# A change to a kernel

A Trainium2 kernel in raw Bass. Each change is traced through the code before it is run; then its result is given, and at the end why.

## The inputs

From the reference program:

~~~python
D_MODEL = 1024
BATCH = 1
SEQ = 1024
DEPTH = 1
DEC_BATCH = 8
DEC_SEQ = 8
PAST_LEN = 4096
PAGE_SIZE = 128
MLA_HEADS = 8
NOPE_DIM = 64
ROPE_DIM = 32
V_DIM = 64
Q_LORA = 384
KV_LORA = 256
MLA_WIDTH = MLA_HEADS * V_DIM
MLA_SCALE = (NOPE_DIM + ROPE_DIM) ** -0.5
ROPE_THETA = 10000.0
Q_BLOCK = 128
CONV_DIM = D_MODEL // 2
CONV_WIDTH = 3
MEM_LEN = 256
X_HEADS = 4
X_HEAD_DIM = 128
X_WIDTH = X_HEADS * X_HEAD_DIM
X_SCALE = X_HEAD_DIM ** -0.5
N_BRANCH = 3
NORM_EPS = 1e-6
DEEPNORM_ALPHA = (2 * DEPTH) ** 0.25
DEEPNORM_BETA = (8 * DEPTH) ** -0.25
NEG_INF = -1e30
SPLIT_SIZES = (Q_LORA, KV_LORA, ROPE_DIM, MLA_WIDTH,
               CONV_DIM, CONV_DIM, CONV_DIM, CONV_DIM,
               X_WIDTH, X_WIDTH, N_BRANCH * D_MODEL)
IN_COLS = int(sum(SPLIT_SIZES))
SPLIT_POINTS = tuple(int(v) for v in np.cumsum(SPLIT_SIZES)[:-1])
kernel_name = "hybrid_mla_shortconv_memxattn_step"
~~~

The reference program's inputs, by name, type and shape:

~~~text
x_prompt: float32 [1, 1024, 1024]
x_sample: float32 [8, 8, 1024]
mem_prompt: float32 [1, 256, 1024]
cache_ckv: float32 [1, 320, 128, 256]
cache_kr: float32 [1, 320, 128, 32]
cache_conv: float32 [1, 8, 2, 512]
cache_mem_k: float32 [1, 8, 256, 4, 128]
cache_mem_v: float32 [1, 8, 256, 4, 128]
page_table: int32 [8, 32]
w_in: float32 [1, 1024, 7328]
q_norm_g: float32 [1, 384]
kv_norm_g: float32 [1, 256]
w_uq: float32 [1, 384, 768]
w_uk: float32 [1, 256, 8, 64]
w_uv: float32 [1, 256, 8, 64]
conv_w: float32 [1, 3, 512]
w_mk: float32 [1, 1024, 512]
w_mv: float32 [1, 1024, 512]
w_p_mla: float32 [1, 512, 1024]
w_p_conv: float32 [1, 512, 1024]
w_p_x: float32 [1, 512, 1024]
w_o: float32 [1, 1024, 1024]
ln_g: float32 [1, 1024]
ln_b: float32 [1, 1024]
~~~

## The kernel

This version passes the check below. Parts that the changes do not touch are left out, as marked.

~~~python
from contextlib import ExitStack
import numpy as np
import concourse.bass as bass
from concourse import mybir
F32 = mybir.dt.float32
F32R = mybir.dt.float32r
I32 = mybir.dt.int32
ALU = mybir.AluOpType
ACT = mybir.ActivationFunctionType
AX = mybir.AxisListType.X
P = 128
BANK = 512
# ... lines 13 to 15 left out
SEQ, DECB, DECS, MEM = 1024, 8, 8, 256
CONV_W = 3
NS = DECB * DECS
T = SEQ + NS
NPT = SEQ // P
NT = NPT + 1
PAST, PAGE = 4096, 128
NPAGES = PAST // PAGE
H, NOPE, ROPE, VD = 8, 64, 32, 64
QK = NOPE + ROPE
HALF = ROPE // 2
QL, KVL = 384, 256
QT, CT = QL // P, KVL // P
MLAW, CONVD, XH, XD = H * VD, D // 2, 4, 128
XW = XH * XD
LAT = QL + KVL + ROPE
# ... lines 32 to 47 left out
PW = T // 4
# ... lines 49 to 53 left out
def f32(ap):
    return ap.bitcast(F32)
class Map:
    def __init__(self, nc, at):
        self.nc, self.at = nc, at
    def __call__(self, name, shape, dt=F32):
        n = 4
        for s in shape[1:]:
            n *= s
        t = self.nc.alloc_sbuf_tensor_at(name, shape, dt, offset=self.at)
        self.at += (n + 31) // 32 * 32
        return t
def project_latents(nc, ps, a, k, at):
# ... lines 67 to 91 left out
    uqh, uql, kvh, kvl = k["uqh"], k["uql"], k["kvh"], k["kvl"]
# ... lines 93 to 99 left out
    tok, kr = k["tok"], k["kr"]
# ... lines 101 to 111 left out
    with ExitStack() as c:
        sem = lambda n: k["sem"]("p1_" + n)
# ... lines 114 to 121 left out
        turned, xh_done, xl_done = sem("turned"), sem("xh_done"), sem("xl_done")
        wh_done, wl_done = sem("wh_done"), sem("wl_done")
        lat_done, squared, kept = sem("lat_done"), sem("squared"), sem("kept")
# ... lines 125 to 129 left out
        def _(sp):
# ... lines 131 to 139 left out
            def t_store(n):
                z, _ = t_set(n)
                kt, pp, cols = t_place(n)
                cols = slice(pp * PW + cols.start, pp * PW + cols.stop)
# ... lines 144 to 146 left out
            def b_store(n):
                blk, part, pp = n // 4, n // 2 % 2, n % 2
                kh, th = ((0, 0), (1, 0), (1, 1))[blk]
                tiles = -((2 * pp + th + 1) * -PW // P)
                sp.wait_ge((xh_done, xl_done)[part], tiles)
# ... lines 152 to 154 left out
            def x_dma(i):
                if i >= 2:
                    sp.wait_ge(turned, i - 1)
# ... lines 158 to 178 left out
            sp.wait_ge(turned, NT)
            sp.dma_start(gq[:, :], a["q_norm_g"][0].rearrange("(t p) -> p t", p=P),
                         allow_slow_non_contiguous=True).then_inc(got, 16)
            sp.dma_start(gkv[:, :], a["kv_norm_g"].broadcast_to([P, KVL])).then_inc(got, 16)
# ... lines 183 to 198 left out
        def _(pe):
            pe.wait_ge(consts, 16)
            def turn(i):
# ... lines 202 to 209 left out
                last.then_inc(turned, 1)
            def latents(i):
# ... lines 212 to 215 left out
                if i >= 2:
                    pe.wait_ge(kept, i - 1)
# ... lines 218 to 248 left out
        def _(act):
            def x_hi(i):
                r = rows(i)
                act.wait_ge(turned, i + 1)
                src = ps[:, 2 * (i % 2):2 * (i % 2) + 2, :].rearrange("p b (j w) -> p (b j) w", w=P)
                nc.scalar.activation(xh[:, :, i * P:i * P + r], src[:, :, 0:r], ACT.Copy).then_inc(xh_done, 1)
            def w_hi(u):
                hi, _, t = halves(u)
                act.wait_ge(w_got[u % RAW], 16 * (u // RAW + 1))
                nc.scalar.activation(hi[:, t, :], wr[:, u % RAW, 0:width(u)], ACT.Copy).then_inc(wh_done, 1)
            def squares(i):
                r = rows(i)
                act.wait_ge(kept, i + 1)
# ... lines 262 to 286 left out
            for j in range(2):
                nc.scalar.activation(kvh[:, j], k["ukv"][:, j], ACT.Copy).then_inc(kv_split, 1)
# ... lines 289 to 301 left out
        def _(dve):
# ... lines 303 to 307 left out
            def x_lo(i):
# ... lines 309 to 312 left out
                dve.tensor_tensor(xl[:, :, tok], src[:, :, 0:r], f32(xh[:, :, tok]), ALU.subtract).then_inc(xl_done, 1)
            def make(n):
                z, again = t_set(n)
                kt, pp, cols = t_place(n)
# ... lines 317 to 327 left out
                dve.tensor_tensor(f[:, 0:2, :], f[:, 1:4:2, :], f[:, 0:2, :], ALU.subtract).then_inc(t_step, 1)
                dve.wait_ge(t_step, 4 * n + 2)
                dve.tensor_tensor(f[:, 3, :], f[:, 3, :], f[:, 0, :], ALU.subtract).then_inc(t_step, 1)
                dve.wait_ge(t_step, 4 * n + 3)
                dve.tensor_tensor(f[:, 2, :], f[:, 2, :], f[:, 3, :], ALU.subtract).then_inc(t_step, 1)
# ... lines 333 to 338 left out
            for i in range(NT):
# ... lines 340 to 342 left out
                dve.tensor_copy(k["tok"][0:r, i, QL:LAT], ps[0:r, b + 1, 0:LAT - QL]).then_inc(kept, 1)
# ... lines 344 to 377 left out
            raw = tok[:, :, QL + KVL:LAT]
            for tt, r in ((slice(0, NPT), P), (slice(NPT, NT), NS)):
                dve.tensor_tensor(krt[0:r, tt], raw[0:r, tt], k["cos"][0:r, tt], ALU.mult)
                dve.tensor_tensor(krs[0:r, tt, 0:HALF], raw[0:r, tt, HALF:ROPE], k["sin"][0:r, tt, 0:HALF], ALU.mult)
                dve.tensor_tensor(krs[0:r, tt, HALF:ROPE], raw[0:r, tt, 0:HALF], k["sin"][0:r, tt, HALF:ROPE],
                                  ALU.mult).then_inc(kr_step, 1)
            dve.wait_ge(kr_step, 2)
            dve.tensor_tensor(kr[:, 0:NPT], krt[:, 0:NPT], krs[:, 0:NPT], ALU.add)
            dve.tensor_tensor(kr[0:NS, NPT], krt[0:NS, NPT], krs[0:NS, NPT], ALU.add)
# ... lines 387 to 390 left out
            dve.tensor_copy(k["cn"][:, :], tok[0:NS, NPT, QL:QL + KVL])
            make(NGR // 2 + 7)
        @block.gpsimd
        def _(pool):
            for u in range(NW):
                hi, lo, t = halves(u)
                pool.wait_ge(wh_done, u + 1)
                mine = slice(0, CUT if u < KT else XW)
                nc.gpsimd.tensor_tensor(lo[:, t, mine], wr[:, u % RAW, mine], f32(hi[:, t, mine]), ALU.subtract
                                        ).then_inc(wl_done, 1)
            pool.wait_ge(lat_done, NT)
            for j in range(2):
                pool.wait_ge(kv_split, j + 1)
                nc.gpsimd.tensor_tensor(kvl[:, j], k["ukv"][:, j], f32(kvh[:, j]), ALU.subtract).then_inc(kv_low, 1)
HEAD_PARTS = (2, 0, 3, 1)
# ... lines 406 to 415 stand in the diff
    k["split"] = qh, ql, kh, kl
    k["split_at"] = k["qkv_at"] + 2 * 4 * 2 * (QT + CT) * P
    assert m.at <= k["top"] - 4 * 3 * P
    order = [NPT] + list(range(NPT))
    LAST = NPT
    with ExitStack() as c:
        sem = lambda n: k["sem"]("p2_" + n)
        out = k["stored"][0]
# ... lines 424 to 437 stand in the diff
                         tok[:, 0:NPT, QL:QL + KVL]).then_inc(out, 16)
            sp.dma_start(a["new_ckv_s"][0].rearrange("b s c -> (b s) c"),
                         tok[0:NS, NPT, QL:QL + KVL]).then_inc(out, 16)
            sp.dma_start(a["new_kr_p"][0, 0].rearrange("(t p) c -> p t c", p=P), kr[:, 0:NPT, :]).then_inc(out, 16)
            sp.dma_start(a["new_kr_s"][0].rearrange("b s c -> (b s) c"), kr[0:NS, NPT, :]).then_inc(out, 16)
            sp.wait_ge(out, 64)
        @block.tensor
        def _(pe):
            def turn(p):
                i = order[p]
# ... lines 448 to 451 left out
                for t in range(QT + CT):
                    at_ = (2 * s, t * P) if t < QT else (2 * s + 1, (t - QT) * P)
                    last = pe.transpose(ps[:, at_[0], at_[1]:at_[1] + r], tok[0:r, i, t * P:(t + 1) * P],
                                        k["ident"][0:r, 0:r])
                if i == NPT:
                    last = pe.transpose(ps[0:ROPE, 2 * s + 1, CT * P:CT * P + r], kr[0:r, i, :], k["ident"][0:r, 0:r])
                last.then_inc(turned, 1)
            def queries(p):
                r, s = rows(order[p]), p % 2
# ... lines 461 to 463 left out
                    pe.wait_ge(q_kept, p)
                for half in range(2):
                    cols = slice(half * 4 * QK, (half + 1) * 4 * QK)
                    for t in range(QT):
                        for n, (x, w) in enumerate(((ch, uqh), (ch, uql), (cl, uqh))):
# ... lines 469 to 510 stand in the diff
                i = order[p]
                r, s = rows(i), p % 2
# ... lines 513 to 525 stand in the diff
            def keep_q(p):
                i = order[p]
                r = rows(i)
                act.wait_ge(q_done, p + 1)
                for half in range(2):
                    cols = slice(half * 4 * QK, (half + 1) * 4 * QK)
# ... lines 532 to 541 stand in the diff
                                     ACT.Copy).then_inc(v_kept, 1)
# ... lines 543 to 565 stand in the diff
                r, s = rows(order[p]), p % 2
# ... lines 567 to 579 stand in the diff
                r = rows(i)
                dve.wait_ge(q_kept, p + 1)
                if p:
                    dve.wait_ge(q_rope, 2 * p)
                qr = (k["q"][:, i, :] if i < NPT else k["q_s"][:, :]).rearrange("p (h n) -> p h n", n=QK)[:, :, NOPE:QK]
                cos = k["cos"][0:r, i, :].unsqueeze(1).broadcast_to([r, H, ROPE])
                sin = k["sin"][0:r, i, :].unsqueeze(1).broadcast_to([r, H, ROPE])
                dve.tensor_tensor(t1[0:r], qr, cos, ALU.mult)
                dve.tensor_tensor(t2[0:r, :, 0:HALF], qr[:, :, HALF:ROPE], sin[:, :, 0:HALF], ALU.mult)
# ... lines 589 to 611 stand in the diff
def prompt_attention(nc, ps, a, k, at):
    m = Map(nc, k["y_at"])
    k["w_mk"] = m("p4_w_mk", [P, KT, XW])
    k["mem"] = Map(nc, k["top"])("p4_mem", [P, MEM // P, D])
    m = Map(nc, at)
    qh, ql, kh, kl = k["split"]
    PR, PT, LAG = 8, 4, 3
    QB = 2 * P
    pr = m("p3_pr", [P, PR, SEQ])
    pt = m("p3_pt", [P, PT, BANK])
    low = m("p3_low", [VD, 2, QB])
    caus_r, id_r = k["caus_r"], k["id_r"]
    nmax, tot, rec = m("p3_nmax", [P, PR]), m("p3_tot", [P, PR]), m("p3_rec", [P, PR])
    assert m.at <= k["split_at"]
    blocks = [(h, j) for h in range(H) for j in BLOCKS]
    NB = len(blocks)
# ... lines 628 to 630 left out
    def turns(g):
        h = g // 4 + 1
        return [("turn", h, part) for part in ((1,), (2, 3), (0,), ())[g % 4]] if g < NB and h < H else []
    PAIRS = [[((0, 0), (0, 1)), ((0, 2), (0, 3))], [((1, 0), (2, 0))], [((2, 1), (2, 2))], [((3, 0), (3, 1))]]
    def pairs(g):
        if not 0 <= g < NB:
            return []
# ... lines 638 to 649 stand in the diff
        h, j = blocks[g]
        both = [(2 * m, 0), (2 * m, 1), (2 * m + 1, 0), (2 * m + 1, 1)]
        return both if m < j else [both[0], both[1], both[3]]
    with ExitStack() as c:
        sem = lambda n: k["sem"]("p3_" + n)
        turned, hi_done, lo_done = sem("turned"), sem("hi_done"), sem("lo_done")
# ... lines 656 to 658 left out
        mem_in, w_mk_in = sem("mem_in"), sem("w_mk_in")
        block = c.enter_context(nc.Block())
        def wait_out(eng, item):
            if item[0] == "turn":
                eng.wait_ge(lo_done, turn_no[item] + 1)
            else:
# ... lines 665 to 673 stand in the diff
        @block.sync
        def _(sp):
            sp.dma_start(k["mem"][:, :, :], a["mem_prompt"][0].rearrange("(t p) d -> p t d", p=P)).then_inc(mem_in, 16)
            sp.dma_start(k["w_mk"][:, :, :], a["w_mk"][0].rearrange("(t p) n -> p t n", p=P)).then_inc(w_mk_in, 16)
            sp.wait_ge(mem_in, 16)
            sp.wait_ge(w_mk_in, 16)
        @block.tensor
        def _(pe):
            def turn(item):
                _, n, part = item
                p = place[item]
                if p >= 2:
# ... lines 686 to 692 stand in the diff
                _, g, m = item
                p = place[item]
                wait_out(pe, ring[p - 2])
                if m == 0:
                    pe.wait_ge(normed, 2 * g + 2)
                for x, (kt, e) in enumerate(members(item)):
                    last = pe.transpose(ps[:, 4 + p % 2, x * P:(x + 1) * P],
                                        pr[:, (2 * g + e) % PR, kt * P:(kt + 1) * P], k["ident"][:, :])
                last.then_inc(turned, 1)
            def scores(n):
                h, i = units[n]
                s, b = h % 2, 2 * (n % 2)
                if h and n % NPT == 0:
                    pe.wait_ge(lo_done, 4 * h - 1)
                elif h and n % NPT == 2:
# ... lines 708 to 710 left out
                q = slice(i * P, (i + 1) * P)
                for ck in range(i // 4 + 1):
                    k0, kn = ck * BANK, min(BANK, (i + 1) * P - ck * BANK)
                    diag = ck == i // 4
                    for j, (x, w) in enumerate(((qh, kh), (qh, kl), (ql, kh))):
# ... lines 716 to 720 left out
            def values(item):
                _, g, m = item
                h, j = blocks[g]
                c = chunk_no[item]
                wait_out(pe, item)
                if m == 0 and g >= 2:
                    pe.wait_ge(y_done, g - 1)
                on = dict(start=(m == 0), stop=(m == j))
                pe.matmul(ps[0:VD, 6 + g % 2, 0:QB], k["v"][:, 2 * m, h, :], pt[:, c % PT, 0:QB], **on)
                q0 = 0 if m < j else P
                last = pe.matmul(ps[VD:2 * VD, 6 + g % 2, q0:QB], k["v"][:, 2 * m + 1, h, :],
                                 pt[:, c % PT, QB:2 * QB - q0], **on)
                last.then_inc(valued, 1)
            behind = []
            for g in range(NB + LAG):
                if g < NB:
# ... lines 737 to 743 stand in the diff
                        turn_probs(item)
# ... lines 745 to 751 stand in the diff
                    behind = pair
            for item in behind:
                values(item)
# ... lines 755 to 761 stand in the diff
                nc.scalar.activation(hi, src, ACT.Copy).then_inc(hi_done, 1)
            def keep(item):
                c = chunk_no[item]
                act.wait_ge(turned, place[item] + 1)
                if c >= PT:
                    act.wait_ge(valued, c - PT + 1)
                src, dst = chunk_ends(item)
                nc.scalar.activation(dst, src, ACT.Copy).then_inc(pt_act, 1)
            def exp(n):
                w, b = (units[n][1] + 1) * P, 2 * (n % 2)
                act.wait_ge(maxed, n + 1)
                if n >= PR:
                    act.wait_ge(turned, block_end[(n - PR) // 2])
# ... lines 775 to 778 left out
            def keep_low(g):
# ... lines 780 to 783 left out
                nc.scalar.activation(low[:, g % 2, q0:QB], ps[VD:2 * VD, 6 + g % 2, q0:QB], ACT.Copy).then_inc(low_done, 1)
            for g in range(NB + LAG + 1):
# ... lines 786 to 799 left out
        def _(dve):
            def lower(item):
                dve.wait_ge(hi_done, turn_no[item] + 1)
                src, hi, lo = turn_ends(item)
                dve.tensor_tensor(lo, src, f32(hi), ALU.subtract).then_inc(lo_done, 1)
            def keep(item):
                c = chunk_no[item]
                dve.wait_ge(turned, place[item] + 1)
# ... lines 808 to 857 left out
G = NPAGES // 4
NG = DECB * G
S, LAG, AHEAD, NAT, NSC, RAWR, IN_FLIGHT = 4, G, 6, G + 11, G + 4, 8, 4
# ... lines 861 to 919 left out
def cross_prompt(nc, ps, a, k, at, e, clear_old):
# ... lines 921 to 926 left out
    kT = m("p4_kT", [P, XH, MEM])
    PR = 4
# ... lines 929 to 940 left out
    with ExitStack() as c:
        sem = lambda n: k["sem"]("p4_" + n)
# ... lines 943 to 946 left out
        turned, kv_done, kv_kept = sem("turned"), sem("kv_done"), sem("kv_kept")
# ... lines 948 to 955 left out
        def _(sp):
            sp.dma_start(e["pages"][:, :], a["page_table"].rearrange("(o b) n -> o (b n)", o=1)
                         .broadcast_to((P, DECB * NPAGES))).then_inc(pages_in, 16)
# ... lines 959 to 970 left out
            sp.wait_ge(q_stored, 16 * 4 * CT)
# ... lines 972 to 979 left out
        def _(pe):
            for t in range(KT):
# ... lines 982 to 984 left out
                if t % 2:
                    last.then_inc(turned, 1)
            def memory(kind, low, chunks):
                for t in chunks:
                    if t % 2 == 0:
                        pe.wait_ge(ml_done, 4 if kind else t // 2 + 1)
                    pe.wait_ge(low, t + 1)
# ... lines 992 to 1033 left out
            def turn_probs(n):
                pair = n // 2
                pe.wait_ge(normed, n + 1)
                if n % 2 == 0 and pair >= 2:
                    pe.wait_ge(pt_done, pair - 1)
# ... lines 1039 to 1042 left out
            def values(f):
                _, h = units[4 * f]
                if f == 0:
                    pe.wait_ge(kv_kept, 4)
                pe.wait_ge(pt_done, 2 * f + 2)
                if f >= 2:
                    pe.wait_ge(y_kept, f - 1)
                for j in range(MT):
                    last = pe.matmul(ps[:, 5 + f % 2, :], mkv[:, 1, j, h * P:(h + 1) * P], pt[:, f % 2, j, :],
                                     start=(j == 0), stop=(j == MT - 1))
                last.then_inc(o_done, 1)
# ... lines 1054 to 1061 left out
        def _(act):
            def mem_high(z):
                act.wait_ge(turned, z + 1)
                nc.scalar.activation(memTh[:, 2 * z:2 * z + 2, :], ps[:, z, :].rearrange("p (t w) -> p t w", w=MEM),
                                     ACT.Copy).then_inc(mh_done, 1)
            def w_high(kind, t):
                nc.scalar.activation(wh[:, kind, t, :], w[kind][:, t, :], ACT.Copy).then_inc(wh_done, 1)
# ... lines 1069 to 1077 left out
            for j in range(MT):
                act.wait_ge(kv_done, MT + j + 1)
                nc.scalar.activation(mkv[:, 1, j, :], ps[:, KV_BANK[1][j], :], ACT.Copy).then_inc(kv_kept, 1)
# ... lines 1081 to 1087 left out
            def keep_probs(pair):
                f = pair // 2
                act.wait_ge(p_turned, 2 * pair + 2)
                if f >= 2:
                    act.wait_ge(o_done, f - 1)
                nc.scalar.activation(pt[:, f % 2, :, pair % 2 * 2 * P:(pair % 2 + 1) * 2 * P],
                                     ps[:, 3 + pair % 2, :].rearrange("p (j w) -> p j w", w=2 * P),
                                     ACT.Copy).then_inc(pt_done, 1)
            def keep_y(f):
                i, h = units[4 * f]
                act.wait_ge(o_done, f + 1)
                nc.scalar.activation(k["y_x"][:, h, i * P:i * P + BANK], ps[:, 5 + f % 2, :], ACT.Copy).then_inc(y_kept, 1)
# ... lines 1100 to 1107 left out
        def _(dve):
            by_seq = lambda x: x.rearrange("p b (h w) -> p h b w", w=DECS)
            def mem_low(z):
                dve.wait_ge(mh_done, z + 1)
                cols = slice(2 * z, 2 * z + 2)
                dve.tensor_tensor(memTl[:, cols, :], ps[:, z, :].rearrange("p (t w) -> p t w", w=MEM),
                                  f32(memTh[:, cols, :]), ALU.subtract).then_inc(ml_done, 1)
            def w_low(t):
                dve.wait_ge(wh_done, t + 1)
                dve.tensor_tensor(wl[:, 0, t, :], w[0][:, t, :], f32(wh[:, 0, t, :]), ALU.subtract).then_inc(wk_low, 1)
# ... lines 1118 to 1172 left out
        def _(pool):
            clear_old()
            for t in range(KT):
                pool.wait_ge(wh_done, KT + t + 1)
                nc.gpsimd.tensor_tensor(wl[:, 1, t, :], w[1][:, t, :], f32(wh[:, 1, t, :]), ALU.subtract).then_inc(wv_low, 1)
# ... lines 1178 to 1183 left out
X_AT = {(T4, 1): 0, (T4, 0): 1, (B22, 1): 2, (B22, 0): 3, (T2, 1): 4, (B21, 0): 5, (B21, 1): 6, (T3, 0): 7,
# ... lines 1185 to 1187 left out
T_ORDER = (T1, T2, T3, T4)
X_BLOCK = 4 * KH * 2 * PW
def load_mem(sp, a, kv, b, done):
    for j, name in enumerate(("cache_mem_k", "cache_mem_v")):
        sp.dma_start(kv[:, j], a[name][0, b].rearrange("(t p) h d -> p t (h d)", p=P)).then_inc(done, 16)
def load_x(sp, k, late, blk, part):
    sp.dma_start(f32(late["x"][blk][part][:, :, :]), k["x_kept"][blk][part]).then_inc(late["x_in"][blk], 16)
def split_high(nc, act, e, n):
    blk = T_ORDER[n]
    hi, lo = e["x"][blk]
    act.wait_ge(e["x_in"][blk], e["x_all"][blk])
    nc.scalar.activation(hi[:, :, :], f32(lo[:, :, :]), ACT.Copy).then_inc(e["t_high"], 1)
def split_low(dve, e, n):
    hi, lo = e["x"][T_ORDER[n]]
    dve.wait_ge(e["t_high"], n + 1)
    dve.tensor_tensor(lo[:, :, :], f32(lo[:, :, :]), f32(hi[:, :, :]), ALU.subtract).then_inc(e["t_low"], 1)
def late_space(nc, k, e, at, dec_at):
# ... lines 1205 to 1217 left out
    x_in = [k["sem"](f"p7_x_in{z}") for z in range(3)]
# ... lines 1219 to 1221 left out
    def x_free(blk, part):
        lo = x_at + X_AT[blk, part] * X_BLOCK
# ... lines 1224 to 1229 left out
def decode_attention(nc, ps, a, k, at, e, late, clear_old):
    R = H * DECS
    HK = BANK // 2
    NB = KVL // 32
# ... lines 1234 to 1236 left out
    kT, rT = e["kT"], e["rT"]
# ... lines 1238 to 1253 left out
    with ExitStack() as c:
        sem = lambda n: k["sem"]("p5_" + n)
# ... lines 1256 to 1265 left out
        item = lambda b, g: b * (G + 1) + g
# ... lines 1267 to 1289 left out
        def _(pe):
# ... lines 1291 to 1304 left out
            def scores(n, part):
                b, new = n // G, n % G == G - S
                x = key_slot(n)
                cols = lambda i, f: ps[f * R:(f + 1) * R, i, 0:S * 64].rearrange("p (x w a) -> p x a w", x=S, a=2)
# ... lines 1309 to 1341 left out
            def values(n):
                b, g = n // G, n % G
                pe.wait_ge(pt_done, n // 2 + 1)
                to, held = acc(b), probs_at(n - n % 2)[1]
                if g == 0:
                    pe.wait_ge(side_kept, b + 1)
                    if 0 < b < DECB - 1:
                        pe.wait_ge(o_normed, b)
                    pe.matmul(ps[0:R, to, 0:KVL], ptn[:, b % 2, :], k["cn"][:, :], start=True, stop=False)
                for f in range(2):
                    for e in range(2):
                        last = pe.matmul(ps[e * R:(e + 1) * R, to, 0:KVL], held[:, n % 2, f, e * R:(e + 1) * R],
                                         raw_c[:, n % NAT, 2 * e + f, :], start=(g == 0 and f == 0 and e == 1),
                                         stop=(g == G - 1 and f == 1))
                last.then_inc(pv_done, 1)
            def pair(p):
# ... lines 1358 to 1396 left out
        def _(act):
# ... lines 1398 to 1404 left out
            def probs(p):
                bank, held = probs_at(p)
# ... lines 1407 to 1409 left out
                nc.scalar.activation(held.rearrange("p g f w -> p (g f w)"), ps[:, bank, :],
                                     ACT.Copy).then_inc(pt_done, 1)
# ... lines 1412 to 1424 left out
            i, h, bank = k["y_x_rest"]
# ... lines 1426 to 1444 left out
        def _(dve):
            def keys(n):
                if n >= 2 * S:
                    dve.wait_ge(scored, (n - 2 * S) // S + 1)
                turn_key_group(dve, e, n)
                turn_key_group(dve, e, n + 1)
                turn_rotary(dve, e, n).then_inc(keys_done, 1)
# ... lines 1452 to 1489 left out
            def probs(p):
                bank, held = probs_at(p)
# ... lines 1492 to 1679 left out
def cross_decode(nc, ps, a, k, at, e):
# ... lines 1681 to 1686 left out
    R = P // XH
    kv_late = m("p6_kv", [P, DECB - FIRST, 2, MT, XW])
    kT = m("p6_kT", [P, 2, XH, MEM])
# ... lines 1690 to 1701 left out
    with ExitStack() as c:
        sem = lambda n: k["sem"]("p6_" + n)
# ... lines 1704 to 1731 left out
        def _(pe):
            def turn(b):
# ... lines 1734 to 1758 left out
            def values(b):
                pe.wait_ge(pt_done, b + 1)
                if b:
                    pe.wait_ge(o_kept, b)
                for j in range(MT):
                    for h in range(XH):
                        last = pe.matmul(ps[h * R:(h + 1) * R, 6, 0:XD], pt[:, b % 2, j, h * R:(h + 1) * R],
                                         kv(b)[:, 1, j, h * XD:(h + 1) * XD], start=(j == 0), stop=(j == MT - 1),
                                         tile_position=(0, h * R))
                last.then_inc(o_done, 1)
# ... lines 1769 to 1787 left out
        def _(act):
            def keys(b):
                act.wait_ge(k_turned, b + 1)
                if b >= 2:
                    act.wait_ge(scored, b - 1)
                nc.scalar.activation(kT[:, b % 2, 2:4, :].rearrange("p h w -> p (h w)"), ps[:, 2 * (b % 2) + 1, :],
                                     ACT.Copy).then_inc(kt_high, 1)
# ... lines 1795 to 1801 left out
            def keep_probs(b):
# ... lines 1803 to 1805 left out
                nc.scalar.activation(pt[:, b % 2, :, :].rearrange("p j w -> p (j w)"), ps[:, 5, 0:MT * P],
                                     ACT.Copy).then_inc(pt_done, 1)
# ... lines 1808 to 1821 left out
        def _(dve):
            def keys(b):
                dve.wait_ge(k_turned, b + 1)
                if b >= 2:
                    dve.wait_ge(scored, b - 1)
                dve.tensor_copy(kT[:, b % 2, 0:2, :].rearrange("p h w -> p (h w)"), ps[:, 2 * (b % 2), :]
                                ).then_inc(kt_low, 1)
# ... lines 1829 to 1846 left out
            def keep_y(b):
                dve.wait_ge(o_turned, b + 1)
                src = ps[:, 7, 0:P].rearrange("p (h w) -> p h w", w=R)
                dve.tensor_copy(k["y_x"][:, :, SEQ + b * DECS:SEQ + (b + 1) * DECS], src[:, :, 0:DECS]).then_inc(y_kept, 1)
# ... lines 1851 to 1860 left out
def merge(nc, ps, a, k, e):
# ... lines 1862 to 1876 left out
    ring = slabs("p7_ring", ring_at, [P, T])
# ... lines 1878 to 1904 left out
    CHAIN = (0, 1, 0, 2, 0, 1, 0)
    STARTS = (A11, S1, A12)
    def banks(g, chain):
        lo = (2 * (g % 2), 4, 6)[chain]
# ... lines 1909 to 1913 left out
    def cols(ap, half):
# ... lines 1915 to 1921 left out
    with ExitStack() as c:
        sem = lambda n: k["sem"]("p7_" + n)
        w_hi, w_lo = e["w_hi"], e["w_lo"]
        prod_done = sem("prod_done")
        kept = {0: sem("s1_kept"), 1: sem("p5_kept"), 2: sem("u2_kept")}
# ... lines 1927 to 1969 left out
        def _(sp):
            def store_gate(g, o):
# ... lines 1972 to 1978 left out
                sp.dma_start(cols(k["g_kept"][br, d + tile], half), slots[:, s % RST]).then_inc(g_out[s % RST], 16)
# ... lines 1980 to 1982 left out
            def load_gate(p):
# ... lines 1984 to 1988 left out
                if bi < 2:
# ... lines 1990 to 1993 left out
                    sp.dma_start(ring[p % 4][:, :], k["g_kept"][BRANCHES[bi], d]).then_inc(ring_in[p % 4], 16)
# ... lines 1995 to 2045 left out
            sp.dma_start(g_b[:, :], a["ln_g"].broadcast_to([P, D])).then_inc(ln_in, 16)
            sp.dma_start(b_b[:, :], a["ln_b"].broadcast_to([P, D])).then_inc(ln_in, 16)
            for part, half in two:
                sp.dma_start(g_two[part, :], a["ln_g"][:, half].broadcast_to([NS, BANK])).then_inc(ln_in, 16)
                sp.dma_start(b_two[part, :], a["ln_b"][:, half].broadcast_to([NS, BANK])).then_inc(ln_in, 16)
# ... lines 2051 to 2082 left out
        def _(pe):
            def product(g, i):
# ... lines 2085 to 2094 left out
                elif i == S2:
                    pe.wait_ge(kept[0], g + 1)
                elif i == A12 and g:
                    pe.wait_ge(added[0], g)
                elif i == S3:
                    pe.wait_ge(kept[2], g + 1)
                elif i == S4:
                    pe.wait_ge(kept[1], g + 1)
# ... lines 2103 to 2107 left out
                lo = banks(g, CHAIN[i]).start
# ... lines 2109 to 2177 left out
        def _(act):
            def keep(g, i):
                if g:
                    act.wait_ge(added[(0, 1, 2)[i]], g)
                nc.scalar.activation(temp[i][:, :, :], sums(g, CHAIN[i]), ACT.Copy).then_inc(kept[i], 1)
# ... lines 2183 to 2198 left out
            def u_high(bi, j):
# ... lines 2200 to 2208 left out
                nc.scalar.activation(uh[bi % 2][j][:, :], u_src[bi][:, j, :], ACT.Copy).then_inc(uh_done, 1)
            def w_o_high(t):
                act.wait_ge(raw_o_in[t % 2], 16 * (t // 2 + 1))
                act.wait_ge(piece_done, 2 * NP * KT)
                nc.scalar.activation(oh[t][:, :], raw_o[t % 2][:, :], ACT.Copy).then_inc(oh_done, 1)
# ... lines 2214 to 2232 left out
            for p in range(NJ):
# ... lines 2234 to 2237 left out
                if p >= 2 * KT:
# ... lines 2239 to 2241 left out
                    nc.scalar.activation(mh[:, d, :], stage[:, d % 2, :], ACT.Copy).then_inc(mh_done, 1)
# ... lines 2243 to 2256 left out
        def _(dve):
            def add(g, o):
                chain, i, part = ((2, A12, 0), (0, S3, 1), (1, S4, 2))[o]
                dve.wait_ge(prod_done, NPROD * g + i + 1)
                dve.wait_ge(kept[part], g + 1)
# ... lines 2262 to 2330 left out
            def w_o_low(t):
# ... lines 2332 to 2334 left out
                dve.tensor_tensor(ol[t][:, :], raw_o[t % 2][:, :], f32(oh[t][:, :]), ALU.subtract).then_inc(ol_done, 1)
            def m_low(d):
                dve.wait_ge(mh_done, d + 1)
                dve.tensor_tensor(ml[d][:, :], stage[:, d % 2, :], f32(mh[:, d, :]), ALU.subtract).then_inc(ml_done, 1)
# ... lines 2339 to 2436 left out
            for i in range(NT):
# ... lines 2438 to 2464 left out
                dve.scalar_tensor_tensor(out=h, in0=h, scalar=mv[0:r, s, 0:1], in1=g_w[0:r, :],
                                         op0=ALU.subtract, op1=ALU.mult).then_inc(scaled, 1)
# ... lines 2467 to 2469 left out
def hybrid_step(nc, a):
    with ExitStack() as c:
        ps = c.enter_context(nc.psum_tensor("ps", [P, 8, BANK], F32))
        keep = Map(nc, (nc.sbuf_base + 63) // 32 * 32)
        sems = []
        def sem(name):
            sems.append(nc.alloc_semaphore(name=name))
            return sems[-1]
# ... lines 2478 to 2488 left out
        k["q_kept"] = nc.dram_tensor("q_kept", [DECB, 32, KVL // 32, H * DECS], F32).ap()
        small = keep.at
        k |= {"ssq": keep("ssq", [P, NT, 2]), "q_s": keep("q_s", [NS, H * QK]), "qx_s": keep("qx_s", [P, XH, NS])}
# ... lines 2492 to 2494 left out
        k["y_x"], k["y_mla"] = keep("y_x", [P, XH, T]), keep("y_mla", [P, H // 2, T])
        k["tok"] = early("tok", [P, NT, LAT])
        k["low"] = early.at
        k["high"] = keep.at
        k["top"] = TOP - 4 * (QT * H * QK + 2 * CT * H * VD)
        attn = Map(nc, keep.at)
        k["cos"], k["sin"] = attn("cos", [P, NT, ROPE]), attn("sin", [P, NT, ROPE])
        k["cnT"], k["krT"], k["cn"] = attn("cnT", [P, CT, NS]), attn("krT", [ROPE, NS]), attn("cn", [NS, KVL])
        decode_at = attn.at
        k["qx"] = attn("qx", [P, XH, SEQ])
        m = Map(nc, k["top"] - 4 * (3 * P))
        k["causal"] = m("causal", [P, P])
        k["caus_r"], k["id_r"] = m("caus_r", [P, P], F32R), m("id_r", [P, P], F32R)
# ... lines 2508 to 2514 stand in the diff
        old += sems
        k["dec_at"] = cross_at + 64 * 1024
        k["kv_at"], k["keys_at"] = decode_at + DEC_SPACE, decode_at
        k["q_rows_at"] = k["kv_at"] + 4 * KV_EARLY * 2 * (MEM // P) * XW
        early = decode_space(nc, k, k["dec_at"])
        before = len(sems)
# ... lines 2521 to 2528 left out
def tables():
    pos = np.zeros((NT, P), np.float32)
    pos[:NPT] = np.arange(SEQ, dtype=np.float32).reshape(NPT, P)
    pos[NPT, :NS] = np.tile(PAST + np.arange(DECS, dtype=np.float32), DECB)
    freq = np.float32(10000.0) ** (-np.arange(HALF, dtype=np.float32) * np.float32(2.0 / ROPE))
# ... lines 2534 to 2568 left out
~~~

## The check

Each version is built for the chip and then run in the instruction-level simulator with its race detector on. The run must end, and the outputs must be finite and agree with the reference within bounds. A version can fail by a data race, a semaphore race, a deadlock, NaN or inf, wrong values, a read of memory that it has not written, or a refusal by the build. The simulator fills memory that was never written with NaN and refuses most reads of bytes that still belong to an earlier tile.

## Change 1, to the kernel above

~~~diff
--- before.py
+++ after.py
@@ -406,10 +406,13 @@
 def make_qkv(nc, ps, a, k, at):
     uqh, uql, kvh, kvl, kr, tok = k["uqh"], k["uql"], k["kvh"], k["kvl"], k["kr"], k["tok"]
     assert at <= k["qkv_at"] - 4 * (2 * QT * H * QK + 4 * CT * H * VD)
-    m = Map(nc, k["qkv_at"])
-    ch, cl = m("p2_ch", [P, 2, QT + CT, P], F32R), m("p2_cl", [P, 2, QT + CT, P], F32R)
+    ch = Map(nc, at)("p2_ch", [P, 2, QT, P], F32R)
     m = Map(nc, k["qkv_low"])
     t1, t2 = m("p2_t1", [P, H, ROPE]), m("p2_t2", [P, H, ROPE])
+    cl = m("p2_cl", [P, 2, QT, P], F32R)
+    assert m.at <= k["high"]
+    gh, gl = k["gh"], Map(nc, k["qkv_at"])("p2_gl", [P, CT, SEQ], F32R)
+    kT = k["kT"]
     m = Map(nc, k["qkv_at"] + 2 * 4 * 2 * (QT + CT) * P)
     qh, ql = m("p3_qh", [QK, 2, SEQ], F32R), m("p3_ql", [QK, 2, SEQ], F32R)
     kh, kl = m("p3_kh", [QK, 2, SEQ], F32R), m("p3_kl", [QK, 2, SEQ], F32R)
@@ -424,14 +427,21 @@
         turned, ch_done, cl_done = sem("turned"), sem("ch_done"), sem("cl_done")
         q_done, k_done, v_done = sem("q_done"), sem("k_done"), sem("v_done")
         q_kept, k_kept, v_kept = sem("q_kept"), sem("k_kept"), sem("v_kept")
-        q_rope, k_rope = sem("q_rope"), sem("k_rope")
+        q_rope = sem("q_rope")
         h_turned, h_high, h_low = sem("h_turned"), sem("h_high"), sem("h_low")
+        first_high, first_low = sem("first_high"), sem("first_low")
         block = c.enter_context(nc.Block())
         def head_ends(n):
             part = HEAD_PARTS[n]
-            hi, lo = (qh, ql) if part < 2 else (kh, kl)
             cols = slice((part % 2) * BANK, (part % 2 + 1) * BANK)
-            return ps[0:QK, (2, 3, 0, 1)[n], :], hi[:, 0, cols], lo[:, 0, cols]
+            bank = (2, 3, 0, 1)[n]
+            if part < 2:
+                return ps[0:QK, bank, :], [qh[:, 0, cols]], [ql[:, 0, cols]]
+            return (ps[0:ROPE, bank, :], [kh[NOPE:QK, s, cols] for s in range(2)],
+                    [kl[NOPE:QK, s, cols] for s in range(2)])
+        def key_ends(u):
+            cols = slice(u // 4 * BANK, (u // 4 + 1) * BANK)
+            return kT[:, u % 4, cols], kh[0:NOPE, 0, cols], kl[0:NOPE, 0, cols]
         @block.sync
         def _(sp):
             sp.dma_start(a["new_ckv_p"][0, 0].rearrange("(t p) c -> p t c", p=P),
@@ -469,42 +479,55 @@
                             last = pe.matmul(ps[0:r, 4 + half, 0:4 * QK], x[:, s, t, 0:r], w[:, t, cols],
                                              start=(t == 0 and n == 0), stop=(t == QT - 1 and n == 2))
                 last.then_inc(q_done, 1)
-            def latent_part(p, j, done, kept):
+            def values(p):
                 if p > 1:
-                    pe.wait_ge(kept, p - 1)
+                    pe.wait_ge(v_kept, p - 1)
+                tokens = slice((p - 1) * P, p * P)
                 for t in range(CT):
-                    for n, (x, w) in enumerate(((ch, kvh), (ch, kvl), (cl, kvh))):
-                        last = pe.matmul(ps[:, 6 + j, :], x[:, p % 2, QT + t, :], w[:, j, t, :],
+                    for n, (x, w) in enumerate(((gh, kvh), (gh, kvl), (gl, kvh))):
+                        last = pe.matmul(ps[:, 7, :], x[:, t, tokens], w[:, 1, t, :],
                                          start=(t == 0 and n == 0), stop=(t == CT - 1 and n == 2))
-                last.then_inc(done, 1)
+                last.then_inc(v_done, 1)
+            def keys(u):
+                if u:
+                    pe.wait_ge(k_kept, u)
+                if u == 1 or u == 5:
+                    pe.wait_ge(first_low, u // 4 + 1)
+                tokens = slice(u // 4 * BANK, (u // 4 + 1) * BANK)
+                pair = slice(u % 4 * P, (u % 4 + 1) * P)
+                for t in range(CT):
+                    for n, (w, x) in enumerate(((kvh, gh), (kvl, gh), (kvh, gl))):
+                        last = pe.matmul(ps[:, 6, :], w[:, 0, t, pair], x[:, t, tokens],
+                                         start=(t == 0 and n == 0), stop=(t == CT - 1 and n == 2))
+                last.then_inc(k_done, 1)
             def head_turn(n):
                 part = HEAD_PARTS[n]
                 tiles = range(part % 2 * 4, part % 2 * 4 + 4)
                 if part < 2:
                     pe.wait_ge(q_rope, 2 * (tiles[-1] + 2))
-                else:
-                    pe.wait_ge(k_rope, tiles[-1] + 1)
-                    pe.wait_ge(k_kept, tiles[-1] + 1)
                 for x, i in enumerate(tiles):
-                    src = k["q"][:, i, 0:QK] if part < 2 else k["k"][:, i, 0, :]
+                    src = k["q"][:, i, 0:QK] if part < 2 else kr[:, i, :]
                     last = pe.transpose(head_ends(n)[0][:, x * P:(x + 1) * P], src, k["ident"][:, :])
                 last.then_inc(h_turned, 1)
             turn(0)
             for p in range(LAST):
                 turn(p + 1)
                 queries(p)
-                if p:
-                    latent_part(p, 0, k_done, k_kept)
+                if p >= 4:
+                    keys(p - 4)
                 if 0 < p < LAST - 1:
-                    latent_part(p, 1, v_done, v_kept)
+                    values(p)
             head_turn(0)
             head_turn(1)
             queries(LAST)
-            latent_part(LAST, 0, k_done, k_kept)
-            latent_part(LAST - 1, 1, v_done, v_kept)
+            keys(4)
+            values(LAST - 1)
+            keys(5)
             head_turn(2)
             head_turn(3)
-            latent_part(LAST, 1, v_done, v_kept)
+            keys(6)
+            values(LAST)
+            keys(7)
         @block.scalar
         def _(act):
             def hi(p):
@@ -513,13 +536,12 @@
                 act.wait_ge(turned, p + 1)
                 if p >= 2:
                     act.wait_ge(q_done, p - 1)
-                if p >= 3:
-                    act.wait_ge(v_done, p - 2)
                 c0 = ps[:, 2 * s, 0:QT * P].rearrange("p (t w) -> p t w", w=P)
                 c1 = ps[:, 2 * s + 1, 0:CT * P].rearrange("p (t w) -> p t w", w=P)
-                nc.scalar.activation(ch[:, s, 0:QT, 0:r], c0[:, :, 0:r], ACT.Copy)
-                last = nc.scalar.activation(ch[:, s, QT:QT + CT, 0:r], c1[:, :, 0:r], ACT.Copy)
-                if i == NPT:
+                last = nc.scalar.activation(ch[:, s, :, 0:r], c0[:, :, 0:r], ACT.Copy)
+                if i < NPT:
+                    last = nc.scalar.activation(gh[:, :, i * P:(i + 1) * P], c1, ACT.Copy)
+                else:
                     nc.scalar.activation(k["cnT"][:, :, :], c1[:, :, 0:r], ACT.Copy)
                     last = nc.scalar.activation(k["krT"][:, :], ps[0:ROPE, 2 * s + 1, CT * P:CT * P + r], ACT.Copy)
                 last.then_inc(ch_done, 1)
@@ -532,10 +554,12 @@
                     last = nc.scalar.activation(k["q"][:, i, cols] if i < NPT else k["q_s"][:, cols],
                                                 ps[0:r, 4 + half, 0:4 * QK], ACT.Copy, scale=MLA_SCALE)
                 last.then_inc(q_kept, 1)
-            def keep_k(p):
-                act.wait_ge(k_done, p)
-                nc.scalar.activation(k["k"][:, order[p], :, 0:NOPE], ps[:, 6, :].rearrange("p (h n) -> p h n", n=NOPE),
-                                     ACT.Copy).then_inc(k_kept, 1)
+            def keep_k(u):
+                act.wait_ge(k_done, u + 1)
+                raw, high, _ = key_ends(u)
+                nc.scalar.activation(raw, ps[:, 6, :], ACT.Copy).then_inc(k_kept, 1)
+                if u % 4 == 0:
+                    nc.scalar.activation(high, ps[0:NOPE, 6, :], ACT.Copy).then_inc(first_high, 1)
             def keep_v(p):
                 act.wait_ge(v_done, p)
                 nc.scalar.activation(k["v"][:, order[p], :, :], ps[:, 7, :].rearrange("p (h n) -> p h n", n=VD),
@@ -543,23 +567,28 @@
             def head_high(n):
                 act.wait_ge(h_turned, n + 1)
                 src, high, _ = head_ends(n)
-                nc.scalar.activation(high, src, ACT.Copy).then_inc(h_high, 1)
+                for to in high:
+                    last = nc.scalar.activation(to, src, ACT.Copy)
+                last.then_inc(h_high, 1)
             hi(0)
             for p in range(LAST):
                 hi(p + 1)
                 keep_q(p)
-                if p:
-                    keep_k(p)
+                if p >= 4:
+                    keep_k(p - 4)
                 if 0 < p < LAST - 1:
                     keep_v(p)
             head_high(0)
             head_high(1)
             keep_q(LAST)
-            keep_k(LAST)
+            keep_k(4)
             keep_v(LAST - 1)
+            keep_k(5)
             head_high(2)
             head_high(3)
+            keep_k(6)
             keep_v(LAST)
+            keep_k(7)
         @block.vector
         def _(dve):
             def lo(p):
@@ -567,13 +596,12 @@
                 dve.wait_ge(ch_done, p + 1)
                 if p >= 2:
                     dve.wait_ge(q_done, p - 1)
-                if p >= 3:
-                    dve.wait_ge(v_done, p - 2)
                 c0 = ps[:, 2 * s, 0:QT * P].rearrange("p (t w) -> p t w", w=P)
                 c1 = ps[:, 2 * s + 1, 0:CT * P].rearrange("p (t w) -> p t w", w=P)
-                dve.tensor_tensor(cl[:, s, 0:QT, 0:r], c0[:, :, 0:r], f32(ch[:, s, 0:QT, 0:r]), ALU.subtract)
-                last = dve.tensor_tensor(cl[:, s, QT:QT + CT, 0:r], c1[:, :, 0:r], f32(ch[:, s, QT:QT + CT, 0:r]),
-                                         ALU.subtract)
+                last = dve.tensor_tensor(cl[:, s, :, 0:r], c0[:, :, 0:r], f32(ch[:, s, :, 0:r]), ALU.subtract)
+                if p:
+                    tokens = slice((p - 1) * P, p * P)
+                    last = dve.tensor_tensor(gl[:, :, tokens], c1, f32(gh[:, :, tokens]), ALU.subtract)
                 last.then_inc(cl_done, 1)
             def rope(p):
                 i = order[p]
@@ -589,23 +617,26 @@
                 dve.tensor_tensor(t2[0:r, :, HALF:ROPE], qr[:, :, 0:HALF], sin[:, :, HALF:ROPE], ALU.mult).then_inc(q_rope, 1)
                 dve.wait_ge(q_rope, 2 * p + 1)
                 dve.tensor_tensor(qr, t1[0:r], t2[0:r], ALU.add).then_inc(q_rope, 1)
-            def key_rope(i):
-                dve.tensor_copy(k["k"][:, i, :, NOPE:QK], kr[:, i, :].unsqueeze(1).broadcast_to([P, H, ROPE])
-                                ).then_inc(k_rope, 1)
             def head_low(n):
                 dve.wait_ge(h_high, n + 1)
                 src, high, low = head_ends(n)
-                dve.tensor_tensor(low, src, f32(high), ALU.subtract).then_inc(h_low, 1)
+                for to, of in zip(low, high):
+                    last = dve.tensor_tensor(to, src, f32(of), ALU.subtract)
+                last.then_inc(h_low, 1)
+            def key_low(u):
+                dve.wait_ge(first_high, u // 4 + 1)
+                _, high, low = key_ends(u)
+                dve.tensor_tensor(low, ps[0:NOPE, 6, :], f32(high), ALU.subtract).then_inc(first_low, 1)
             lo(0)
             for p in range(LAST):
                 lo(p + 1)
                 rope(p)
-                if p:
-                    key_rope(order[p])
-            key_rope(order[LAST])
+                if p == 4:
+                    key_low(0)
             head_low(0)
             head_low(1)
             rope(LAST)
+            key_low(4)
             head_low(2)
             head_low(3)
 BLOCKS = [3, 0, 2, 1]
@@ -638,12 +669,13 @@
         return [[("chunk", g - g % 4 + b, m) for b, m in pair] for pair in PAIRS[g % 4]]
     def chunks(g):
         return [item for pair in pairs(g) for item in pair]
+    by_pe = lambda g: [item for item in turns(g) if item[2] < 2]
     ring = []
     for g in range(NB + LAG):
-        ring += chunks(g - LAG)[:2] + turns(g) + chunks(g - LAG)[2:]
+        ring += chunks(g - LAG)[:2] + by_pe(g) + chunks(g - LAG)[2:]
     place = {r: p for p, r in enumerate(ring)}
     chunk_no = {r: c for c, r in enumerate([r for r in ring if r[0] == "chunk"])}
-    turn_no = {r: c for c, r in enumerate([r for r in ring if r[0] == "turn"])}
+    turn_no = {r: c for c, r in enumerate([r for g in range(NB) for r in turns(g)])}
     block_end = [place[("chunk", g, j)] + 1 for g, (_, j) in enumerate(blocks)]
     def members(item):
         _, g, m = item
@@ -665,9 +697,11 @@
                 eng.wait_ge((pt_act, pt_dve)[chunk_no[item] % 2], chunk_no[item] // 2 + 1)
         def turn_ends(item):
             _, n, part = item
-            hi, lo = (qh, ql) if part < 2 else (kh, kl)
             cols = slice((part % 2) * BANK, (part % 2 + 1) * BANK)
-            return ps[0:QK, 4 + place[item] % 2, :], hi[:, n % 2, cols], lo[:, n % 2, cols]
+            if part < 2:
+                return ps[0:QK, 4 + place[item] % 2, :], qh[:, n % 2, cols], ql[:, n % 2, cols]
+            raw = k["kT"][n % 2 * NOPE:(n % 2 + 1) * NOPE, n // 2, cols]
+            return raw, kh[0:NOPE, n % 2, cols], kl[0:NOPE, n % 2, cols]
         def chunk_ends(item):
             w = len(members(item)) * P
             return ps[:, 4 + place[item] % 2, 0:w], pt[:, chunk_no[item] % PT, 0:w]
@@ -686,7 +720,7 @@
                     wait_out(pe, ring[p - 2])
                 for j in range(4):
                     i = (part % 2) * 4 + j
-                    src = k["q"][:, i, n * QK:(n + 1) * QK] if part < 2 else k["k"][:, i, n, :]
+                    src = k["q"][:, i, n * QK:(n + 1) * QK]
                     last = pe.transpose(ps[0:QK, 4 + p % 2, j * P:(j + 1) * P], src, k["ident"][:, :])
                 last.then_inc(turned, 1)
             def turn_probs(item):
@@ -737,7 +771,7 @@
                     scores(2 * g)
                 if not pairs(g - LAG):
                     scores(2 * g + 1)
-                    for item in turns(g):
+                    for item in by_pe(g):
                         turn(item)
                 for x, pair in enumerate(pairs(g - LAG)):
                     for item in pair:
@@ -745,7 +779,7 @@
                     if x == 0 and g < NB:
                         scores(2 * g + 1)
                     if x == 0:
-                        for item in turns(g):
+                        for item in by_pe(g):
                             turn(item)
                     for item in behind:
                         values(item)
@@ -755,7 +789,8 @@
         @block.scalar
         def _(act):
             def high(item):
-                act.wait_ge(turned, place[item] + 1)
+                if item[2] < 2:
+                    act.wait_ge(turned, place[item] + 1)
                 if item[1] >= 2:
                     act.wait_ge(scored, (item[1] - 1) * NPT)
                 src, hi, _ = turn_ends(item)
@@ -2508,7 +2543,8 @@
         project_latents(nc, ps, a, k, attn.at)
         cross_at = attn.at
         k["q"] = attn("q", [P, NPT, H * QK])
-        k["k"] = attn("k", [P, NPT, H, QK])
+        k["kT"] = attn("kT", [P, H // 2, SEQ])
+        k["gh"] = attn("gh", [P, CT, SEQ], F32R)
         k["v"] = attn("v", [P, NPT, H, VD])
         make_qkv(nc, ps, a, k, attn.at)
         prompt_attention(nc, ps, a, k, attn.at)
~~~

### Trace

1. The hunks in order.
- `make_qkv` maps: `ch` moves to `at` as [P, 2, QT, P]; `cl` moves behind `t1`, `t2`; new `gh`, `gl` [P, CT, SEQ] and `kT`.
- Semaphores: `k_rope` goes, `first_high` and `first_low` come. `head_ends` for parts 2, 3 uses `ps[0:ROPE, bank]` and both slots of `kh`, `kl`. New `key_ends`.
- PE: `values` (bank 7) and `keys` (bank 6) replace `latent_part`; `head_turn` loses two waits and reads `kr`; the schedule changes.
- ACT `hi` loses the `v_done` wait and writes `gh`. `keep_k(u)` writes `kT` and, for u = 0, 4, `kh[0:NOPE, 0]`. `head_high` loops.
- DVE `lo` loses the `v_done` wait and writes `gl`; `key_rope` goes; `key_low` comes.
- `prompt_attention`: `by_pe`, `ring`, `turn_no`; `turn_ends` takes key parts from `kT`; ACT `high` skips `turned` for parts 2, 3.
- `hybrid_step`: `k["k"]` is replaced by `kT` and `gh`.

2. Space. `kT` is 4·1024·4 = 16384 bytes and `gh` 8192, together 24576, equal to the old `k` (8·8·96·4). `attn.at` does not move. `gl` takes 8192 bytes from `qkv_at`, below `qh` at +10240. `ch` takes 3072 bytes at `at`. The printed assert gives `at <= qkv_at - 34816`, where 34816 = 4·(4608 + 4096). If the split weights fill those bytes, `ch` needs 3072 bytes of slack that the assert does not cover. `qkv_at` and the weights' addresses are left out, as are `qkv_low` and the room below `k["high"]`.

3. Are `gh` and `gl` written before they are read? `order = [8, 0, …, 7]`, so `hi(p)` and `lo(p)` write tile p−1. `values(p)` reads tile p−1 and follows `queries(p)`. `keys(0)` at p = 4 reads tokens 0:512, tiles 0 to 3, the last from `lo(4)`; it follows `queries(4)`. `keys(4)` reads tiles 4 to 7 after `queries(8)`. The waits at the head of `queries` (461 to 463) are left out. Each tile of `gh`, `gl` is written once, so the removed `v_done` waits guarded a reuse that is gone. `q_done >= p - 1` still guards the slots of `ch` and `cl`.

4. Is bank 6 free when `keys(u)` writes it? `keep_k(0)` issues two reads: the first carries `k_kept`, the second `first_high`. `key_low(0)` waits `first_high >= 1`, which also puts it after the matmuls through `k_done`. `keys(1)` waits `k_kept >= 1` and `first_low >= 1`, covering all three readers. For u = 4: `first_high` reaches 2, `first_low` 2, and `keys(5)` waits 5//4 + 1 = 2. `keys(2)`, (3), (4), (6), (7) wait `k_kept >= u`, the only reader. ACT and DVE never overlap on the bank.

5. Can these waits form a cycle? DVE runs lo(5), rope(4), key_low(0), lo(6). `key_low(0)` needs `keep_k(0)`, which follows `hi(5)`, `keep_q(4)` and needs `keys(0)`. PE then issues values(4), turn(6), queries(5), keys(1); `queries(5)` needs only lo(5), already behind. In the tail PE runs head_turn 0, 1, queries(8), keys(4), values(7), keys(5). `key_low(4)` follows `rope(8)`, which needs `keep_q(8)`, ahead of `keep_k(4)` on ACT. `head_low(2)` follows and needs `head_turn(2)`, issued after keys(5). Every chain points backwards.

6. Bank 7: `values(p)` waits `v_kept >= p - 1`; `values(8)` needs `keep_v(7)`, which sits before `keep_k(5)` on ACT and waits `v_done >= 7`. The counts agree.

7. Do the head turns overwrite banks still being read? `HEAD_PARTS = (2, 0, 3, 1)` with banks 2, 3, 0, 1. `head_turn(0)` writes bank 2, last used by turn(7) and read by hi(7), lo(7); it follows `queries(7)`, which consumes `cl` from lo(7). Its order against lo(7) rests on the unseen wait in `queries`. `head_turn(1)` waits `q_rope >= 10`. `head_turn(2)` writes bank 0 after `queries(8)`, likewise. `kr` comes from the earlier block and turn(0) already transposes it. Shapes: `kr[:, i, :]` [128, 32] goes to [32, 128].

8. `head_high` for n = 0, 2 writes `kh[64:96, s]` from `ps[0:32]`; `head_low` reads PSUM at partition 0 and `kh` at 64, writing `kl` at 64. Only one input is in SBUF, so the rule on two SBUF inputs is not touched. `h_high` rides on the last copy. `kh[0:64, 0]` from `keep_k` is disjoint in partitions. Both slots of the rotary rows are filled here and never rewritten, since `turn_ends` now writes only `0:NOPE`.

9. Values of `kT`. `keys(u)` takes weight columns u%4·128 onward, heads 2(u%4) and 2(u%4)+1, so head n lies at partitions (n%2)·64, index n//2, as `turn_ends` reads. Head 0 is u = 0 and 4, partitions 0:64. The layout agrees.

10. Ordering in `prompt_attention`. `turn_no` enumerates parts 1, 2, 3, 0 per head, the same order the ring gave, so `hi_done` and `lo_done >= 4h - 1` keep their meaning. `high` for key parts reads `kT` from the previous block; slot reuse for head 2 onward waits `scored >= (n - 1)·8`. The ring holds two PE turns per head and `wait_out(pe, ring[p - 2])` still maps through `turn_no`. The ACT and DVE loop orders are left out.

11. Is `lower` legal for the key parts? `dve.tensor_tensor(lo, src, f32(hi), ALU.subtract)` now has `src` in SBUF: `k["kT"][n % 2 * NOPE:(n % 2 + 1) * NOPE, n // 2, cols]`, and `hi = kh[0:NOPE, n % 2, cols]`. At g = 1, `turns` gives ("turn", 1, 2) and ("turn", 1, 3). For n = 1, `src` starts at partition 64 and `hi` at partition 0, both SBUF. The Trainium skill, "VectorE: DVE Perf Modes", states that the compiler back end compares the start partitions of the SBUF inputs of `tensor_tensor` and refuses the instruction with NCC_IBIR297 when they differ. The exemption there concerns pointer scalars in PSUM on other ops. Before the change `src` was PSUM. Heads 1, 3, 5, 7 give eight such instructions; heads 2, 4, 6 start at 0 on both inputs. The matching ACT copy has one input and is not covered by that rule.

12. Weighing. Step 11 is static and holds on every schedule, and the build for the chip comes before the simulator, so it is met first. Behind it rank the unsettled placements of `ch` and `cl` in step 2 (an overlap with the split weights, or the new assert, itself a refusal) and the orders in steps 3 and 7 that depend on unseen waits. The semaphore counts and layouts that are printed close. The forecast is a refusal at build of `lower` for the odd heads.

Verdict before the run: the build refuses it (chance of passing: 20 in 100).

### Result

The version passed the check. It also gave the right result on a Trainium2 chip.

## Why change 1 passed

A near version failed with a data race:

~~~text
PsumBankConflict: PSUM bank conflict (core 0): DVE READ(ps) and the earlier Activation READ(ps) both use PSUM bank 6, partitions 0-31, and nothing orders them: the earlier instruction is Activation instruction #90 and engine DVE is only synchronized with Activation instructions through #89.
Prior Instruction I-1996 : ACT Activation out=[dt.float32@kT_1548_set:[[4096, 128], [1, 512]]] in=[dt.float32@ps_set+3072:[[4096, 128], [1, 512]], 0, 1, 0] func=ActivationFunctionType.Copy  update:S[p2_k_kept]++1
[cut]
~~~

From that version to this one:

~~~diff
--- before.py
+++ after.py
@@ -558,7 +558,7 @@
                 act.wait_ge(k_done, u + 1)
                 raw, high, _ = key_ends(u)
+                nc.scalar.activation(raw, ps[:, 6, :], ACT.Copy).then_inc(k_kept, 1)
                 if u % 4 == 0:
                     nc.scalar.activation(high, ps[0:NOPE, 6, :], ACT.Copy).then_inc(first_high, 1)
-                nc.scalar.activation(raw, ps[:, 6, :], ACT.Copy).then_inc(k_kept, 1)
             def keep_v(p):
                 act.wait_ge(v_done, p)
~~~

The tightest place is PSUM bank 6 at u = 0 and u = 4, where two ACT copies and the DVE subtract of `key_low` read the same bank. The rule stands in the message and in the Trainium skill, "PSUM — Partial Sum Buffer": two engines on one bank and quadrant collide, read against read included, with wrong data or an error status.

`keep_k` issues the `kT` copy first (`then_inc(k_kept, 1)`) and the `high` copy last (`then_inc(first_high, 1)`). That page gives the ScalarE queue as strict FIFO, and the checker took `dve.wait_ge(first_high, u // 4 + 1)` as covering both copies. `keys(1)` and `keys(5)` then wait on `k_kept` and on `first_low` (1, then 2) before overwriting the bank.

The near version swapped the two copies. `first_high` rose after Activation #89, and the `kT` copy, #90 (I-1996, updating `p2_k_kept`), still read bank 6 with nothing ordering the DVE read against it. The message does not name the DVE instruction; `key_low` is the only DVE reader of bank 6 in `make_qkv`, and `first_high` is its only wait. Partitions 0-31 lie in both reads. That version on a chip: not run.

The trace in hindsight. Step 11 decided the forecast: "For n = 1, `src` starts at partition 64 and `hi` at partition 0, both SBUF." The reading is right: heads 1, 3, 5, 7, two parts each, eight instructions. The Trainium skill, "VectorE: DVE Perf Modes", does state that the compiler back end refuses such a `tensor_tensor`. Result and page disagree: this build accepted it, and the chip run was right. Step 12 assumed that this kernel's build applies that check. The same page lists this form, two SBUF inputs that start in different quadrants, as a possible hang with a later VectorE instruction. That hang condition went untraced; the DVE loop order is left out, and one good run does not rule it out. The passing version keeps these instructions.

Step 4 closed correctly, but "ACT and DVE never overlap on the bank" rests on `first_high` riding on the last copy; the step listed that order without saying that the claim depends on it. Step 5 was wrong that "`queries(5)` needs only lo(5)": the printed `pe.wait_ge(q_kept, p)` also makes it wait for `keep_q(4)`, which ACT issues before `keep_k(0)`, so no cycle follows. The placement doubts of step 2 did not bite.

To carry over. When one engine reads a PSUM bank twice and a second engine then reads the same quadrant of it, check that the second engine's wait covers the last of those reads, as `first_high` does here by riding on it. A DVE `tensor_tensor` with SBUF inputs at partitions 64 and 0 was built here, so treat that form as a hang risk to trace rather than a certain refusal.
